# A change to a kernel

A Trainium2 kernel in raw Bass. Each change is traced through the code before it is run; then its result is given, and at the end why.

## The inputs

From the reference program:

~~~python
D_MODEL = 2048
BATCH = 1
SEQ = 256
DEPTH = 1
DEC_BATCH = 8
DEC_SEQ = 1
PAST_LEN = 2048
PAGE_SIZE = 128
HEAD_DIM = 128
H_DN = 8
H_MOBA = 8
W_DN = H_DN * HEAD_DIM
W_MOBA = H_MOBA * HEAD_DIM
W_MIX = W_DN + W_MOBA
CONV_W = 4
CONV_CH = 3 * W_DN
DN_CHUNK = 64
MOBA_BLOCK = 256
MOBA_TOPK = 3
MOBA_Q_CHUNK = 16
N_BUCKETS = 32
MAX_DISTANCE = 128
N_MEM = 256
H_X = 4
W_X = H_X * HEAD_DIM
D_FF = -(-(8 * D_MODEL) // (3 * 256)) * 256
ALPHA = (2 * DEPTH) ** 0.25
BETA_INIT = (8 * DEPTH) ** -0.25
LN_EPS = 1e-5
RMS_EPS = 1e-6
L2_EPS = 1e-6
OFF_ZA = 3 * W_DN
OFF_BA = 4 * W_DN
OFF_AA = OFF_BA + H_DN
OFF_QB = OFF_AA + H_DN
OFF_KB = OFF_QB + W_MOBA
OFF_VB = OFF_KB + W_MOBA
W_IN_COLS = OFF_VB + W_MOBA
kernel_name = 'hybrid_gdn_moba_decoder_step'
~~~

The reference program's inputs, by name, type and shape:

~~~text
x_prompt: float32 [1, 256, 2048]
x_sample: float32 [8, 1, 2048]
cache_k: float32 [1, 160, 128, 8, 128]
cache_v: float32 [1, 160, 128, 8, 128]
cache_mem_k: float32 [1, 8, 256, 4, 128]
cache_mem_v: float32 [1, 8, 256, 4, 128]
state_dn: float32 [1, 8, 8, 128, 128]
state_conv: float32 [1, 8, 3, 3072]
page_table: int32 [8, 16]
mem_prompt: float32 [1, 256, 2048]
w_in: float32 [1, 2048, 7184]
dn_conv_w: float32 [1, 4, 3072]
dn_a_log: float32 [1, 8]
dn_dt_bias: float32 [1, 8]
dn_norm_w: float32 [1, 128]
w_out: float32 [1, 2048, 2048]
rel_bias: float32 [32, 8]
x_wq: float32 [1, 2048, 512]
x_wkv: float32 [1, 2048, 1024]
x_wo: float32 [1, 512, 2048]
ffn_w1: float32 [1, 2048, 11264]
ffn_w2: float32 [1, 5632, 2048]
ln_g: float32 [1, 3, 2048]
ln_b: float32 [1, 3, 2048]
~~~

## The kernel

This version passes the check below. Parts that the changes do not touch are left out, as marked.

~~~python
from contextlib import ExitStack
import math
import numpy as np
import concourse.bass as bass
from concourse import mybir
F32 = mybir.dt.float32
F32R = mybir.dt.float32r
I32 = mybir.dt.int32
U32 = mybir.dt.uint32
ACT = mybir.ActivationFunctionType
ALU = mybir.AluOpType
AXX = mybir.AxisListType.X
# ... lines 13 to 19 left out
H = 8
# ... lines 21 to 35 left out
CONV_ROWS = NSAMP * (CONV_W - 1) * 24
# ... lines 37 to 91 left out
def wait(eng, steps, name, i=0):
    eng.wait_ge(steps.sem, steps.at(name, i))
def build(nc, a, o):
    ctx = ExitStack()
    with ctx:
# ... lines 97 to 100 left out
        def steps(name, names, start=0):
            return Steps(sem(name), names, start)
# ... lines 103 to 160 left out
        sc = small(CONV_ROWS)
        sc_v = sc.rearrange("p (b j c) -> p j c b", b=NSAMP, j=3)
# ... lines 163 to 236 left out
        acc2 = sb("acc2", [P, T])
        sX = ExitStack()
        xq = sb("xq", [P, HX, T], stack=sX)
        xk = sb("xk", [P, NSAMP, HX, N_MEM], stack=sX)
        mem_h = sb("mem_h", [P, KC, N_MEM], F32R, sX)
        with ExitStack() as staged:
            mem_in = sb("mem_in", [P, KC, N_MEM], stack=staged)
        mem_l = sb("mem_l", [P, KC, N_MEM], F32R, sX)
        mem_k = sb("mem_k", [P, HX, N_MEM], stack=sX)
        mem_v = sb("mem_v", [P, 2, HX * P], stack=sX)
        xqz = sb("xqz", [P, NSAMP * HX * 32], stack=sX)[:]
        sX.close()
        spare = C[:, _C["levels"][0]:]
        at = 0
        def room(width, rows_=P):
            nonlocal at
            at += width
            return spare[0:rows_, at - width:at]
        xpz = room(2 * NSAMP * HX * 8).rearrange("p (t b h c) -> p t b h c", t=2, b=NSAMP, h=HX)
        xp_stat = room(6 * HX).rearrange("p (s n) -> p s n", s=3)
        xs_stat = room(3)
        xprob = acc2[:, 0:N_MEM]
        xo_rows = room(4 * P, 8)
        def xv(b):
            return xk[:, b].rearrange("p h n -> p (h n)").rearrange("p (t h n) -> p t h n", t=2, h=HX)
        assert at <= C_COLS - _C["levels"][0]
        xt_flat = xt[:].rearrange("p k n -> p (k n)")
        xatt_p, xatt_pt = xt_flat[:, 0:2048], xt_flat[:, 2048:4096]
        sF = ExitStack()
        gh = sb("gh", [P, KC, T], F32R, sF)
        gl = sb("gl", [P, KC, T], F32R, sF)
        sg = sb("sg", [P, T], stack=sF)
        gu = sb("gu", [P, 2, T], stack=sF)
        state = sb("state", [P, 2, H, P], stack=sF)
        ub = sb("ub", [P, 2, H, P], stack=sF)
        rx = sb("rx", [P, 2, 5, T + 8], F32R, sF)
        wgb = sb("wgb", [P, 8, 2], stack=sF)
        tw = sb("tw", [P, 2, T], stack=sF)
        fsum = sb("fsum", [P, 4, T], stack=sF)
        sF.close()
        psum_g = ctx.enter_context(nc.psum_tensor("psum_g", [P, 2, 512], F32))
        M = ctx.enter_context(nc.psum_tensor("M", [P, 6, 512], F32))
        d_const, d_tabs, d_small, d_ab = (sem(n) for n in ("d_const", "d_tabs", "d_small", "d_ab"))
        d_x = [sem(f"d_x{g}") for g in range(PARTS)]
        d_w, d_v, d_y = ([sem(f"{n}{g}") for g in range(PARTS - 1)] for n in ("d_w", "d_v", "d_y"))
        d_eye = sem("d_eye")
        d_mem, mem_out = sem("d_mem"), sem("mem_out")
        raw_full = [sem(f"raw_full{s}") for s in range(2)]
        hi_done, raw_used, mm_done, psum_free = (sem(n) for n in ("hi_done", "raw_used", "mm_done", "psum_free"))
        gr_done = sem("gr_done")
        conv_kept = sem("conv_kept")
        s_out = sem("s_out")
        s_pe = steps("s_pe", ["ab", "abt", "cum", "gr"])
        s_act = steps("s_act", [f"{n}{g}" for g in range(PARTS) for n in ("hx", "hw", "hv")] + ["h2", "abt", "beta", "exp", "ln1", "ea", "ngc", "eg", "dtot", "kdec",
            "sdec", "sbeta", "beta2", "ghc", "ptab", "gr", "brow"])
        s_dve = steps("s_dve", [f"{n}{g}" for g in range(PARTS) for n in ("lx", "lw", "lv")] + ["l2", "sel1", "sel2", "sel", "ab", "y", "mn", "sp", "g", "gsp", "bsp", "tot", "bdec",
            "cv0", "cv1", "cv1a", "cv2", "cv2a"])
        s_pool = steps("s_pool", ["ab0", "neg", "relr"])
        q_pool, q_dve = (steps(f"q_{e}", [name]) for e, name in (("pool", "clear"), ("dve", "spread")))
        a_pe = steps("a_pe", ["norm"])
        a_act = steps("a_act", ["silu_qk", "silu_s", "silu_v", "square", "log", "rsq"])
        a_dve = steps("a_dve", [f"t{k}{s}" for s in range(3) for k in range(4)] + ["smp"])
        a_nrm = steps("a_nrm", ["q", "k"])
        a_pool = steps("a_pool", ["edge"])
        n_act, n_pe, n_dve = (steps(f"n_{e}", names) for e, names in (("act", ["sq", "log", "rsq"]), ("pe", ["sum"]),
                                                                    ("dve", ["q", "k"])))
        se_act = steps("se_act", ["rows0"])
        se_dve = steps("se_dve", ["rows1", "gate", "best", "best_i", "best_f", "picked", "pick", "page_f", "wide"])
        d_ptab = sem("d_ptab")
        lv = range(LEVELS)
        b_pe = steps("b_pe", ["gcb", "kk", "kt", "qk", "vt"] + [f"{n}{l}" for l in lv[1:-1] for n in ("t1_", "xt_")] +
                     [f"{n}{LEVELS - 1}" for n in ("t1_", "yt_", "xt_")] + ["kc", "u0", "s1", "u1", "s2", "o", "rms"])
        b_act = steps("b_act", ["egb", "dec", "kcn", "u0", "s1", "u1", "sq", "oc", "log", "rsq"])
        b_dve = steps("b_dve", ["da", "qd", "at0", "rk", "kd", "qkd", "vb", "ct", "t1_0", "x_0", "y_1"] +
                      [n for l in lv[1:-2] for n in (f"t1_{l}", f"x_{l}", f"y_{l + 1}")] +
                      [f"t1_{LEVELS - 2}", f"x_{LEVELS - 2}", f"t1_{LEVELS - 1}", f"y_{LEVELS - 1}", "y_end", "sdec", "sf", "ow"])
        b_mask = steps("b_mask", ["tg"] + [f"cm{l}" for l in lv])
        e_pe = steps("e_pe", ["index", "own", "pt"])
        e_act = steps("e_act", ["exp", "pt"])
        e_dve = steps("e_dve", ["prod", "last", "c0", "index"] + [f"c{n}" for n in range(1, BLOCKS)] +
                      ["own", "max", "rsum", "norm", "diag", "pv"])
        e_pool = steps("e_pool", ["zp", "zk"])
        e_out = sem("e_out")
        c_pe = steps("c_pe", ["tv", "sc", "tp", "oo"])
        c_act = steps("c_act", ["tv", "e", "tp"])
        c_dve = steps("c_dve", ["big", "mx", "rc", "pr", "oo"])
        z_act, z_dve = (steps(f"z_{e}", [name]) for e, name in (("act", "z"), ("dve", "oz")))
        slope_in = [sem(f"slope_in{s}") for s in range(2)]
        v_full = [sem(f"v_full{s}") for s in range(3)]
        v_used, v_weights = sem("v_used"), sem("v_weights")
        d_state = [sem(f"d_state{s}") for s in range(2)]
        g_pe = steps("g_pe", ["kq", "rows0", "rows1", "turn"])
        g_act = steps("g_act", ["r0", "r1"])
        g_dve = steps("g_dve", ["kqp", "clear", "a", "k", "zk", "qk", "gq", "zq", "v0", "v1", "keep", "r0", "r1", "so"])
        w_pe = steps("w_pe", ["fold"])
        w_act = steps("w_act", ["rows"])
        w_dve = steps("w_dve", ["out"])
        u_out = sem("u_out")
        h_in, h_ub = ([sem(f"{n}{s}") for s in range(2)] for n in ("h_in", "h_ub"))
        h_out = [sem(f"h_out{s}") for s in range(2)]
        h_dve = steps("h_dve", ["g", "k", "s"])
        f_pe = steps("f_pe", ["rms", "read2", "read3"])
        f_act = steps("f_act", ["sq", "log", "rsq", "hi2", "hi3", "hi0", "hi1"])
        f_dve = steps("f_dve", ["ow", "lo2", "oz", "lo3", "lo0", "lo1"])
        k_full = [sem(f"k_full{s}") for s in range(K_RING)]
        k_used = sem("k_used")
        d_resid = sem("d_resid")
        sum_done, sq_made, sq_added = (sem(n) for n in ("sum_done", "sq_made", "sq_added"))
        SUMS, SQUARES = (0, 16, 16, 32), (0, 16, 16, 32)
        q4 = range(4)
        LN_PARTS = [slice(0, 2), slice(2, 4), slice(4, 8), slice(8, 12), slice(12, 14), slice(14, 16)]
        NG = len(LN_PARTS)
        ROUND = (0, None, 1)
        l_pe = steps("l_pe", ["sum", "var"])
        l_act = steps("l_act", ["log", "rstd"] + [f"{n}{g}" for g in range(NG) for n in "ah"])
        l_dve = steps("l_dve", ["mean", "msq", "var", "vmax", "c0", "c1", "n0", "n1", "c2", "n2", "c3", "n3", "c4", "n4", "c5", "n5"])
        l_lo = steps("l_lo", [f"lo{g}" for g in range(NG)])
        xk_full, xv_full = sem("xk_full"), [sem(f"xv_full{g}") for g in range(2)]
        m_act, m_dve = (steps(f"m_{e}", [f"{n}{g}" for g in range(PARTS)]) for e, n in (("act", "h"), ("dve", "l")))
        x_pool = steps("x_pool", ["zero"])
        x_pe = steps("x_pe", ["sc", "ss", "pt", "st", "v0", "out", "v1", "so", "half", "sum", "sq"])
        x_act = steps("x_act", ["exp", "sexp", "pt", "mv", "oh", "row0", "row1", "soh"])
        x_dve = steps("x_dve", ["qz", "mx", "smx", "rc", "src", "spn", "pn", "xpz", "mv", "ol", "row2", "row3", "sol"])
        r_act = steps("r_act", ["gb", "h0", "q0", "h1", "q1", "h2", "q2", "h3", "h4", "q3", "log", "rstd"])
        r_dve = steps("r_dve", ["gb", "l0", "l1", "half", "l2", "l3", "l4", "s1", "s2", "s3", "s4", "sum", "p1", "p2", "p3", "p4", "sq",
                                "mean", "msq", "var", "vmax"])
        gh_done, gl_done = sem("gh_done"), sem("gl_done")
        wg_done, fx_done, sg_done, gu_done = (sem(n) for n in ("wg_done", "fx_done", "sg_done", "gu_done"))
        ctr_done, scl_done, aff_done, up_done, low_done = (sem(n) for n in ("ctr_done", "scl_done", "aff_done", "up_done", "low_done"))
        y_ready, y_out = sem("y_ready"), sem("y_out")
        STAGES = {}
        at_unit = 0
        for name, n in (("q", 8), ("a", 32), ("b", 16), ("out", 16), ("wk", 4), ("xq", 4), ("wv", 4), ("xo", 4),
                        ("w1a", 32), ("w2a", 16), ("w1b", 32), ("w2b", 16), ("w1c", 24), ("w2c", 16)):
            STAGES[name] = (at_unit // 4, n // 4)
            at_unit += n
        UNITS = 4 * (STAGES["a"][1] + STAGES["b"][1])
        KEY_UNITS = 4 * STAGES["a"][1]
        PAIR_FIRST, PAIR_SPAN = 11, 8
        A_, B_, C_, D_ = 2, 3, 4, 5
        def pair_at(u):
            p, r = divmod(u - PAIR_FIRST, PAIR_SPAN)
            return (p, r) if 0 <= p < 4 else (-1, -1)
        def bank4(b):
            return M[:, b].rearrange("p (w n) -> p w n", n=P)
        def halves(b, second=0):
            return M[:, b, second * 256:second * 256 + 256].rearrange("p (h n) -> p h n", h=2)
        def flat4(x):
            return x.rearrange("p w n -> p (w n)")
        BURST_UNITS = sorted([u for u in range(KEY_UNITS) if u not in (5, 9)] + [18, 26])
        def bursts_at(u):
            return [j for j in range(KEY_UNITS) if BURST_UNITS[j] == u]
        def groups_at(u, end):
            group = 2 * (u - KEY_UNITS - 3) + end - 1
            return (group,) if 0 <= group < 16 else ()
        FIRST_HEAD = KEY_UNITS + 3
        FIRST_Z = KEY_UNITS + 8
        block = ctx.enter_context(nc.Block())
        def load_unit(sp, turn, u, src, nk=KC):
            sp.wait_ge(raw_used, turn * 4 + (u + 1))
            sp.dma_start(raw[:, u % 2, 0:nk], src).then_inc(raw_full[u % 2], 16)
        def upper(act, turn, u, nk=KC):
            act.wait_ge(raw_full[u % 2], turn * 32 + 16 * (u // 2 + 1))
            act.wait_ge(mm_done, turn * 4 + (u + 1))
            nc.scalar.copy(wh[:, u % 2, 0:nk], raw[:, u % 2, 0:nk]).then_inc(hi_done, 1)
        def lower(eng, turn, u, nk=KC):
            eng.wait_ge(hi_done, turn * 4 + (u + 1))
# ... lines 404 to 410 left out
        def products(pe, out, s, w_at, x_hi, x_lo, nk, before=lambda k: None, after=lambda k: None, done=None, order=(),
                     read=None, read_at=()):
# ... lines 413 to 488 left out
        def _(sp):
# ... lines 490 to 508 left out
            sp.dma_start(sc, a["state_conv_t"]).then_inc(d_tabs, 16)
# ... lines 510 to 704 left out
        def _(act):
# ... lines 706 to 844 left out
            def value_rows(j):
                wait(act, c_pe, "tv", j)
# ... lines 847 to 852 left out
            def turned(j):
                wait(act, c_pe, "tp", j)
# ... lines 855 to 1117 left out
        def _(dve):
# ... lines 1119 to 1380 left out
            def scores_max(j):
                wait(dve, c_pe, "sc", j)
# ... lines 1383 to 1396 left out
            def head_out(j):
                wait(dve, c_pe, "oo", j)
# ... lines 1399 to 1624 left out
            wait(dve, x_pe, "sc")
# ... lines 1626 to 1843 left out
        def _(pe):
# ... lines 1845 to 1960 left out
                elif s == 19:
                    wait(pe, b_dve, "y_end", p)
                    each(lambda h: col(A_, h), lambda h: rk[:, h], lambda h: yi[:, 2 * h + 1], range(2))
                    each(lambda h: col(A_, h, 256), lambda h: yi[:, 2 * h], lambda h: vb[:, 2 * h], range(2))
                elif s == 21:
                    wait(pe, b_act, "u0", p)
                    each(lambda h: col(B_, h), lambda h: kd[:, 2 * h], lambda h: uu[:, 2 * h], range(2))
                elif s == 23:
                    wait(pe, b_act, "s1", p)
                    for h in range(2):
                        nc.tensor.matmul(col(C_, h), yi[:, 2 * h + 1], vb[:, 2 * h + 1], start=True, stop=False)
                        last = nc.tensor.matmul(col(C_, h), kcn[:, h], s1[:, h], start=False, stop=True)
                    last.then_inc(b_pe.sem, 1)
                elif s == 25:
                    wait(pe, b_act, "u1", p)
                    each(lambda h: col(B_, h, 256), lambda h: kd[:, 2 * h + 1], lambda h: uu[:, 2 * h + 1], range(2))
                    for h in range(2):
                        nc.tensor.matmul(col(A_, 2 * h), uu[:, 2 * h], qkd[:, 2 * h], start=True, stop=True)
                        nc.tensor.matmul(col(A_, 2 * h + 1), uu[:, 2 * h + 1], qkd[:, 2 * h + 1], start=True, stop=False)
                        last = nc.tensor.matmul(col(A_, 2 * h + 1), s1[:, h], qd[:, h], start=False, stop=True)
                    last.then_inc(b_pe.sem, 1)
                elif s == 27:
                    wait(pe, b_act, "sq", p)
                    nc.tensor.matmul(M[:, C_], ones, flat4(at0), start=True, stop=True).then_inc(b_pe.sem, 1)
            def value_turn(j):
                pe.wait_ge(psum_free, 4 * turn + KEY_UNITS + j + 3)
                if j == 0:
                    wait(pe, a_act, "log", 7)
                else:
                    wait(pe, c_dve, "oo", j - 1)
                for t in range(2):
                    last = nc.tensor.transpose(M[:, D_, t * P:(t + 1) * P], kv[:, H + j, t * P:(t + 1) * P], ident)
                last.then_inc(c_pe.sem, 1)
            def head_scores(j):
                if j == 0:
                    wait(pe, n_act, "log")
                for t in range(2):
                    out = M[:, 1, P * t:P * t + P * (t + 1)]
                    last = nc.tensor.matmul(out, qb[:, j, t * P:(t + 1) * P], kv[:, j, 0:P * (t + 1)], start=True, stop=True)
                last.then_inc(c_pe.sem, 1)
            def head_turn(j):
                wait(pe, c_dve, "pr", j)
                for w in range(3):
                    last = nc.tensor.transpose(M[:, 1, w * P:(w + 1) * P], att_p[:, w * P:(w + 1) * P], ident)
                last.then_inc(c_pe.sem, 1)
            def head_values(j):
                wait(pe, c_act, "tp", j)
                nc.tensor.matmul(M[:, D_, 256:256 + P], vk_rows[:, 0], att_pt[:, 0], start=True, stop=True)
                nc.tensor.matmul(M[:, D_, 256 + P:512], vk_rows[:, 0], att_pt[:, 1], start=True, stop=False)
                nc.tensor.matmul(M[:, D_, 256 + P:512], vk_rows[:, 1], att_pt[:, 2], start=False, stop=True).then_inc(c_pe.sem, 1)
            def page_values(group):
                if group == 0:
                    pe.wait_ge(v_weights, 1)
                    wait(pe, e_act, "pt")
                elif group % 2 == 0:
                    wait(pe, w_act, "rows", group // 2 - 1)
                pe.wait_ge(v_full[group % 3], 48 * (group // 3 + 1))
                for d in range(TOPK):
                    for e_ in range(8):
                        rows = 32 * (e_ % 4)
                        last = nc.tensor.matmul(M[rows:rows + 4, 0, (group % 2) * P:(group % 2 + 1) * P],
                                                weights[d][:, group, e_], v_pages[3 * (group % 3) + d][:, e_ * P:(e_ + 1) * P],
                                                start=(d == 0 and e_ < 4), stop=(d == TOPK - 1 and e_ >= 4),
                                                skip_group_check=True)
                last.then_inc(v_used, 1)
            def state_rows(s):
                pe.wait_ge(d_state[s], 16 * 8)
                if s == 0:
                    wait(pe, g_dve, "keep")
                for h in range(H):
                    for g in range(4):
                        b = 4 * s + g
                        nc.tensor.matmul(M[32 * g:32 * g + 16, 2 + s, 0:P], zk[:, b, h], state_half(b, h // 4)[:, h % 4],
                                         start=(h == 0), stop=False, skip_group_check=True)
                for g in range(4):
                    last = nc.tensor.matmul(M[32 * g:32 * g + 16, 2 + s, 0:P], vz[:, 4 * s + g], ident, start=False, stop=True,
                                            skip_group_check=True)
                last.then_inc(g_pe.sem, 1)
            def beside(u, k):
                j = u - FIRST_HEAD
# ... lines 2041 to 2049 stand in the diff
                        wait(pe, se_act, "rows0")
                        wait(pe, se_dve, "wide")
                        for d in range(TOPK):
                            for g in range(4):
                                last = nc.tensor.matmul(M[32 * g:32 * g + 32, 0, 16 * d:16 * d + 16], wide[:, 32 * d:32 * d + 32],
                                                        ident[0:64, g:64:4], start=True, stop=True)
                        last.then_inc(e_pe.sem, 1)
                    elif u == KEY_UNITS + 2:
                        wait(pe, n_act, "sq")
                        nc.tensor.matmul(M[:, 1, 0:P], ones, smp_rs.rearrange("p c b -> p (c b)"), start=True,
                                         stop=True).then_inc(n_pe.sem, 1)
                elif k == 5:
                    if u == KEY_UNITS + 1:
                        wait(pe, e_dve, "index")
                        nc.tensor.matmul(M[0:64, 0, 448:449], prod.rearrange("p b h -> p (b h)"), ones[:, 0:1], start=True,
                                         stop=True).then_inc(e_pe.sem, 1)
                    elif 0 <= u - KEY_UNITS - 5 < NSAMP:
                        b = u - KEY_UNITS - 5
                        wait(pe, w_act, "rows", b)
                        if b == 0:
                            wait(pe, e_dve, "diag")
                            nc.tensor.matmul(M[:, 0, 320:384], const("ones", 64), own_diag, start=True, stop=True)
                        for s in range(2):
                            at_b = 256 + 8 * b + 4 * s
                            last = nc.tensor.matmul(M[:, 0, at_b:at_b + 4], v_rows[:, s], const("fold"), start=True, stop=True)
                        last.then_inc(w_pe.sem, 1)
                elif k == 7:
                    for group in groups_at(u, 0):
                        page_values(group)
                elif k == 9:
                    if u == KEY_UNITS + 3:
                        wait(pe, e_dve, "norm")
                        for e_ in range(8):
# ... lines 2083 to 2090 stand in the diff
                        nc.tensor.matmul(M[:, 4, 0:64], ones, dsm[:, 0].rearrange("p b h -> p (b h)"), start=True,
                                         stop=True).then_inc(g_pe.sem, 1)
                    elif u == UNITS - 3:
                        wait(pe, g_act, "r1")
                        wait(pe, g_dve, "r1")
                        for s in range(2):
                            last = nc.tensor.transpose(M[:, 4, s * P:(s + 1) * P], u_rows[:, s], ident)
                        last.then_inc(g_pe.sem, 1)
# ... lines 2099 to 2104 stand in the diff
                        nc.tensor.matmul(M[:, 4, 256:320], ones, f_tmp[:, 0].rearrange("p h b -> p (h b)"), start=True,
                                         stop=True).then_inc(f_pe.sem, 1)
            def behind(u):
                for j in bursts_at(u):
                    score(j // 4, j % 4)
                if u in (UNITS - 5, UNITS - 4):
                    state_rows(u - (UNITS - 5))
                for group in groups_at(u, 1):
                    page_values(group)
            mixed = tuple(range(8, KC)) + tuple(range(8))
            for u in range(UNITS):
                i = u // 4 - 1
                if 0 <= i < n and u % 4 == 2:
                    norms(i)
                if u == UNITS - 1:
                    unit(pe, turn, u, XH, XL, after=lambda k: beside(u, k), order=mixed, read=f_pe.sem, read_at=(11, 15))
                else:
                    unit(pe, turn, u, XH, XL, after=lambda k: beside(u, k))
                behind(u)
            def gathered(i, sums, squares):
                pe.wait_ge(sum_done, SUMS[i + 1])
                for j, x in enumerate(sums):
                    nc.tensor.matmul(M[:, 0, 0:T], ones, x, start=(j == 0), stop=False)
                pe.wait_ge(sq_added, SUMS[i + 1])
                for j, x in enumerate(squares):
                    nc.tensor.matmul(M[:, 1, 0:T], ones, x, start=(j == 0), stop=False)
            def last_sum(i, turn, units, x_last):
                pe.wait_ge(psum_free, 4 * turn + units + 2)
                for x in x_last:
                    last = nc.tensor.matmul(M[:, 0, 0:T], ones, x, start=False, stop=(x is x_last[-1]))
                last.then_inc(l_pe.sem, 1)
            def last_square(i, sq_last):
                pe.wait_ge(sq_made, SQUARES[i + 1])
                for x in sq_last:
                    last = nc.tensor.matmul(M[:, 1, 0:T], ones, x, start=False, stop=(x is sq_last[-1]))
                last.then_inc(l_pe.sem, 1)
            def normed(i):
                return lambda k: [wait(pe, l_lo, f"lo{g}", i) for g in range(NG) if LN_PARTS[g].start == k]
            turn, n = STAGES["out"]
            for u in range(4):
                unit(pe, turn, u, XH, XL, order=mixed,
                     before=lambda k: wait(pe, f_dve, f"lo{k // 4}") if u == 0 and k % 4 == 0 else None)
            with pe.Fori(1, n) as i:
                for u in range(4):
                    unit(pe, i + turn, u, XH, XL)
            gathered(0, [acc[:]], [acc2[:]])
            turn_out, (turn, n) = turn, STAGES["wk"]
            wait(pe, m_dve, f"l{PARTS - 1}")
            MH, ML = (lambda k: mem_h[:, k]), (lambda k: mem_l[:, k])
            def statistics(k):
                if k == 3:
                    last_sum(0, turn_out, 16, [xf[:, 15]])
                elif k == 7:
                    last_square(0, [xt[:, 1]])
            for u in range(4):
                unit(pe, turn, u, MH, ML, width=N_MEM, after=statistics if u == 0 else lambda k: None)
            turn, n = STAGES["xq"]
            for u in range(4):
                unit(pe, turn, u, XH, XL, before=normed(0) if u == 0 else lambda k: None)
            pe.wait_ge(psum_free, 4 * (turn + n) + 2)
            for h in range(HX):
                for t in range(2):
                    last = nc.tensor.matmul(M[:, h, t * 256:(t + 1) * 256], xq[:, h, t * P:(t + 1) * P], mem_k[:, h],
                                            start=True, stop=True)
            last.then_inc(x_pe.sem, 1)
            wait(pe, x_dve, "qz")
            pe.wait_ge(xk_full, 16 * NSAMP)
            for bh in range(2):
                for h in range(HX):
                    for g in range(4):
                        b = 4 * bh + g
                        at = (b * HX + h) * 32
                        last = nc.tensor.matmul(M[32 * g:32 * g + 32, 4, 0:N_MEM], xqz[:, at:at + 32], xk[:, b, h],
                                                start=(bh == 0 and h == 0), stop=(bh == 1 and h == HX - 1),
                                                skip_group_check=True)
            last.then_inc(x_pe.sem, 1)
            turn, n = STAGES["wv"]
            def memory_values(u):
                pe.wait_ge(raw_used, turn * 4 + (u + 3))
                w_at = lambda w, k: w[:, u % 2].rearrange("p (k c) n -> p k (c n)", c=4)[:, k]
# ... lines 2185 to 2343 left out
~~~

## The check

Each version is built for the chip and then run in the instruction-level simulator with its race detector on. The run must end, and the outputs must be finite and agree with the reference within bounds. A version can fail by a data race, a semaphore race, a deadlock, NaN or inf, wrong values, a read of memory that it has not written, or a refusal by the build. The simulator fills memory that was never written with NaN and refuses most reads of bytes that still belong to an earlier tile.

## Change 1, to the kernel above

~~~diff
--- before.py
+++ after.py
@@ -2041,9 +2041,9 @@
                 p, r = pair_at(u)
                 if k % 4 == 3 and 0 <= r < 7:
                     delta(p, 4 * r + k // 4)
-                if k == 3 and 0 <= j - 1 < H:
+                if k == 4 and 0 <= j - 1 < H:
                     head_turn(j - 1)
-                elif k == 6 and 0 <= j - 1 < H:
+                elif k == 8 and 0 <= j - 1 < H:
                     head_values(j - 1)
                 if k == 1:
                     if u == KEY_UNITS + 1:
@@ -2083,8 +2083,6 @@
                             last = nc.tensor.matmul(M[0:96, 0, 64 * e_:64 * e_ + 64], probs[:, e_:256 * TOPK:8], ident[0:64, 0:64],
                                                     start=True, stop=True)
                         last.then_inc(e_pe.sem, 1)
-                    if 0 <= j < H:
-                        value_turn(j)
                     if u == KEY_UNITS + 10:
                         wait(pe, g_dve, "kqp")
                         wait(pe, b_act, "rsq", 3)
@@ -2099,6 +2097,9 @@
                 elif k == 13:
                     if 0 <= j < H:
                         head_scores(j)
+                elif k == 14:
+                    if 0 <= j < H:
+                        value_turn(j)
                 elif k == 10:
                     if u == UNITS - 1:
                         wait(pe, f_act, "sq")
~~~

### Trace

1. Hunks in order.
   - Hunk 1: `head_turn(j - 1)` moves from k == 3 to k == 4, and `head_values(j - 1)` from k == 6 to k == 8. Bank 1, bank D_ = 5 and `c_pe` are touched.
   - Hunk 2: `value_turn(j)` leaves k == 9 (bank D_ columns 0:256, `c_pe`).
   - Hunk 3: `value_turn(j)` is placed at k == 14, after `head_scores(j)` at k == 13.

2. Numbers. STAGES gives "a" 32 units and "b" 16, so KEY_UNITS = 32, UNITS = 48 and FIRST_HEAD = 35. Head j = 0 starts at u = 35, j = 3 at u = 38 and j = 7 at u = 42. The turns and values of head 7 fall at u = 43.

3. Hunk 1, `head_turn`. It now follows `delta` at k == 3 and still precedes the k == 5 work. It waits `wait(pe, c_dve, "pr", j)` and writes bank 1. At u = 36 that is head 0; at u = 43, head 7. The next writer of bank 1, `head_scores(j)` at k == 13, remains later on PE and after `wait(pe, c_act, "tp", j)`. No new order is lost here.

4. Hunk 1, `head_values`. Does the move past `page_values` at k == 7 close a cycle? At u = 36, group 2 waits for `w_act` "rows" 0. `head_turn(0)` has already been issued at k == 4, so the `c_pe` "tp" increment that ACT needs does not sit behind that wait. The only increment delayed is "oo", used by `wait(dve, c_pe, "oo", j)`. No printed line makes `w_act` rows depend on it. No cycle is visible.

5. Hunks 2 and 3, PE's own waits. `value_turn(j)` needs `psum_free` 4 * turn + 35 + j, which is 4 * turn + u, and for j > 0 `c_dve` "oo" of j − 1. Head j − 1's values are issued at k == 8 of that same unit, before k == 14, so the wait can be met. `head_scores` now runs before these waits; for j = 0 it keeps `wait(pe, n_act, "log")`, and for j > 0 PE has already passed `c_act` "tp" j − 1, after which the bank 1 transposes have been read out. The `elif k == 14` arm is reachable, since no earlier arm takes 14.

6. Counting on `c_pe`. It is declared `steps("c_pe", ["tv", "sc", "tp", "oo"])` and every function does a plain `then_inc(c_pe.sem, 1)`. Each name is only a position: head j's tv is 4j + 1, sc is 4j + 2, tp is 4j + 3, oo is 4j + 4. The issue order on PE is now sc, tv, tp, oo.
   - j = 0: `head_scores(0)` brings the count to 1 and `value_turn(0)` to 2.
   - j = 3: scores bring 13, the transposes 14.
   - j = 7: scores bring 29, the transposes 30.

7. Who waits at these values? DVE's `scores_max(j)` does `wait(dve, c_pe, "sc", j)`, value 4j + 2. That is now met by the later transposes; matmuls complete in program order on PE, as the Trainium skill's TensorE page states, so the scores are also finished. That side is late but sound.

8. ACT's `value_rows(j)` begins `wait(act, c_pe, "tv", j)`, value 4j + 1. That is now met by `head_scores(j)`. Is there another edge that holds ACT until the transposes into `M[:, D_, t * P:(t + 1) * P]` are done? The body is left out, but the name and the use of `vk_rows` in `head_values` make it the evacuation of D_ columns 0:256. PE, in turn, waits in `value_turn` for `a_act` log 7 or `c_dve` "oo" j − 1, both of the past, and never for `c_act` "tv". So ACT's read of head j and PE's write of head j are unordered by these lines. For j = 0 ACT may read bank 5 once the count is 1, while PE is only entering `value_turn(0)`.

9. Could ACT's position in its queue rescue this? `upper` waits on `mm_done`, and a call for a sufficiently late unit ahead of `value_rows` would cover k == 14 by accident. The call sites are left out, so this is not settled. No printed line supplies the edge.

10. Kind of failure. All `c_pe` increments come from one in-order engine, so no two unordered increments compete for one wait; the semaphore itself is well formed. The fault is a ScalarE read against a TensorE write in the same bank and partitions, which the Trainium skill's PSUM page calls a collision with wrong data. Wrong values would follow in `vk_rows`, but the race detector meets the unordered pair first. No wait on `c_pe` asks for a count that is never reached, since the count still totals four per head.

11. Weighing. Hunk 1 holds. The swap of tv and sc leaves ACT's wait released one step early for all eight heads. The forecast is a data race on bank D_ between `value_turn` and `value_rows`, with a small remainder for an unseen ordering on ACT.

Verdict before the run: it fails with a data race (chance of passing: 6 in 100).

### Result

The version failed with a data race.

~~~text
PsumBankConflict: PSUM bank conflict (core 0): Activation READ(M) and the earlier PE WRITE(M) both use PSUM bank 7, partitions 0-31, and nothing orders them: the earlier instruction is PE instruction #3465 and engine Activation is only synchronized with PE instructions through #3460.
Prior Instruction I-10784 :  PE Matmult out=[dt.float32@M_set+2688:[[3072, 128], [1, 128]]] in=[dt.float32@C_set:[[2078, 128], [1, 128]], dt.float32@kv_set+2240:[[4224, 128], [1, 128]]] start_tensor_calc=True stop_tensor_calc=True is_transpose=True tile_size=(128, 128) tile_position=(0, 0)  update:S[c_pe]++1
Current Instruction I-3610 : ACT TensorCopy wait:S[c_pe]>=1 out=[dt.float32@kring_set+5376:[[6144, 128], [1, 256]]] in=[dt.float32@M_set+2560:[[3072, 128], [1, 256]]]  update:S[c_act]++1
~~~

## Trying a fix

Steps 6 and 8 found this. ACT's read of M_set+2560 waits for `S[c_pe]>=1`, now reached by `head_scores(0)` at #3460. The earlier PE write, #3465 at M_set+2688, is the second value transpose. The declared names must follow the new issue order.

~~~diff
--- before.py
+++ after.py
@@ -318,5 +318,5 @@
         e_pool = steps("e_pool", ["zp", "zk"])
         e_out = sem("e_out")
-        c_pe = steps("c_pe", ["tv", "sc", "tp", "oo"])
+        c_pe = steps("c_pe", ["sc", "tv", "tp", "oo"])
         c_act = steps("c_act", ["tv", "e", "tp"])
         c_dve = steps("c_dve", ["big", "mx", "rc", "pr", "oo"])
~~~

With "sc" at 4j + 1 and "tv" at 4j + 2, `scores_max` waits for the scores and `value_rows` for both transposes; "tp" and "oo" keep their counts. The risk is a deadlock: ACT now stays in `value_rows(j)` until k == 14, and a left-out ACT step behind it may feed an earlier PE wait, such as "rsq" 3 at u = 42, k == 9. A pass is more likely. Chance of passing: 76 in 100.

The patched version passed the check.

The passing run confirms the renumbering and shows that the deadlock feared in the forecast does not occur; that risk rested on left-out ACT lines. The version was not run on a chip. The patch cures the fault: each name again stands for its own increment, with no wait added and all three moves kept. The run does not test the hunks singly. All printed `c_pe` increments are covered by the one declaration.

## Why change 1 failed

The deciding rule comes from the code: a wait's value is a position in the name list, so a name stands for its own plain increment only where the list follows the issue order. In the passing kernel `value_turn` stood at k == 9, ahead of `head_scores` at k == 13, so the first count of each head meant the transposes.

A chip would be harmed too: ACT could read before the transposes land, and the PSUM page makes overlapping access to one bank and quadrant an error with wrong data. Not run on a chip.

The trace in hindsight. The trace's forecast of a data race was right. Steps 6 and 8 decided it, and the recounts 1 and 2, 13 and 14, 29 and 30 hold. The patched version changes only the order of the names they count.

Step 4 misplaces a wait: it answers for k == 7 with "At u = 36, group 2 waits for `w_act` "rows" 0". That wait exists in unit 36, but not at k == 7. `groups_at(36, 0)` gives 2 · 1 + 0 − 1 = 1, so k == 7 runs group 1, and an odd group has no `w_act` wait. Group 2 comes from `behind(36)`, after `head_values(0)` at k == 8. Its conclusion of no cycle is unaffected.

Step 8 inferred the body of `value_rows` from names; the message confirms a 256-column ACT copy out of bank 5 of M. Step 9 left open a rescue through ACT's queue; the message settles that none ordered this pair.

To carry over. When a change reorders increments on a semaphore whose waits are positions in a name list, recount each name against the new issue order and ask what each wait's value now proves.
